# Transformer layer with forgetting attention, top-k sparse attention and gated feed-forward

A Trainium2 kernel in Tile, and a series of changes to it. Each change is traced through the code, then its result is given.

The kernel splits float32 operands into a high and a low float32r part, so that each projection is three matmuls per 128-row slice accumulated in PSUM. `project` builds the tiles `Q1`, `K1`, `Q2`, `K2` and `V` for a pair of heads one step ahead of `head`, which computes scores in `S`, a softmax in `p`, transposes through `T` and an output in `O`, for the forgetting branch and then for the sparse branch, whose masks `topk` leaves in `SM`. Head outputs, gates and the first branch's gated projection pass through the DRAM tiles `odr`, `gdr` and `mdr`; `branch` and its callback `emit_b` read them back, and the output projection, layer norms and feed-forward follow. Buffers come from tagged pools: a tile takes a slot at its first write, in code order within its tag, and the slot returns when its last reader is done. The framework generates the semaphore waits from these reads and writes.

## The reference

~~~python
import math
import jax, jax.numpy as jnp
from jax import lax
import numpy as np
D_MODEL = 1024
BATCH = 1
SEQ = 1024
DEPTH = 1
FOX_HEADS = 8
FOX_DIM = 64
FOX_W = FOX_HEADS * FOX_DIM
DSA_HEADS = 8
DSA_DIM = 64
DSA_W = DSA_HEADS * DSA_DIM
IDX_HEADS = 8
IDX_DIM = 64
TOPK_MAX = 256
D_FF = 2816
QB = 128
ALPHA = (2.0 * DEPTH) ** 0.25
BETA = (8.0 * DEPTH) ** -0.25
LN_EPS = 1e-5
NEG_INF = -1e30
IDX_SCALE = (IDX_HEADS ** -0.5) * (IDX_DIM ** -0.5)
IN_WIDTHS = (FOX_W, FOX_W, FOX_W, FOX_HEADS,
             DSA_W, DSA_W, DSA_W, IDX_HEADS * IDX_DIM, IDX_DIM, IDX_HEADS,
             D_MODEL, D_MODEL)
IN_SCALES = (1.0, 1.0, BETA, 1.0,
             1.0, 1.0, BETA, 1.0, 1.0, 1.0,
             1.0, 1.0)
N_IN = sum(IN_WIDTHS)
kernel_name = "fox_dsa_gated_hybrid_deepnorm"
def _layer_norm(x, g, b):
    xf = x.astype(jnp.float32)
    mu = jnp.mean(xf, axis=-1, keepdims=True)
    var = jnp.mean(jnp.square(xf - mu), axis=-1, keepdims=True)
    y = (xf - mu) * lax.rsqrt(var + LN_EPS)
    return (y * g.astype(jnp.float32) + b.astype(jnp.float32)).astype(x.dtype)
def _alibi_slopes(n_heads):
    h = jnp.arange(n_heads, dtype=jnp.float32)
    return jnp.exp2(-8.0 * (h + 1.0) / n_heads)
def _split_columns(proj):
    points = [int(p) for p in np.cumsum(IN_WIDTHS)[:-1]]
    return jnp.split(proj, points, axis=-1)
def _fox_attention(q, k, v, f_logit):
    B, L, H, dh = q.shape
    scale = dh ** -0.5
    c = jnp.cumsum(jax.nn.log_sigmoid(f_logit.astype(jnp.float32)), axis=1)
    c = jnp.transpose(c, (0, 2, 1))
    kpos = jnp.arange(L)
    def block(i):
        start = i * QB
        qb = lax.dynamic_slice_in_dim(q, start, QB, axis=1)
        cb = lax.dynamic_slice_in_dim(c, start, QB, axis=2)
        qpos = start + jnp.arange(QB)
        s = jnp.einsum('bqhd,bkhd->bhqk', qb, k).astype(jnp.float32) * scale
        s = s + (cb[..., None] - c[:, :, None, :])
        s = jnp.where(kpos[None, :] <= qpos[:, None], s, NEG_INF)
        p = jax.nn.softmax(s, axis=-1).astype(v.dtype)
        return jnp.einsum('bhqk,bkhd->bqhd', p, v)
    o = lax.map(block, jnp.arange(L // QB))
    return jnp.transpose(o, (1, 0, 2, 3, 4)).reshape(B, L, H * dh)
def _dsa_attention(q, k, v, iq, ik, iw):
    B, L, H, dh = q.shape
    scale = dh ** -0.5
    topk = min(TOPK_MAX, L // 4)
    slopes = _alibi_slopes(H)
    kpos = jnp.arange(L)
    gather = jax.vmap(lambda arr, idx: arr[idx])
    def block(i):
        start = i * QB
        qpos = start + jnp.arange(QB)
        iqb = lax.dynamic_slice_in_dim(iq, start, QB, axis=1)
        iwb = lax.dynamic_slice_in_dim(iw, start, QB, axis=1)
        rel = jax.nn.relu(jnp.einsum('bqhd,bkd->bqhk', iqb, ik).astype(jnp.float32))
        score = jnp.einsum('bqh,bqhk->bqk', iwb.astype(jnp.float32) * IDX_SCALE, rel)
        score = jnp.where(kpos[None, None, :] <= qpos[None, :, None], score, NEG_INF)
        _, idx = lax.top_k(score, topk)
        kg = gather(k, idx)
        vg = gather(v, idx)
        qb = lax.dynamic_slice_in_dim(q, start, QB, axis=1)
        dist = (qpos[None, :, None] - idx).astype(jnp.float32)
        s = jnp.einsum('bqhd,bqkhd->bhqk', qb, kg).astype(jnp.float32) * scale
        s = s - slopes[None, :, None, None] * dist[:, None]
        s = jnp.where((dist >= 0.0)[:, None], s, NEG_INF)
        p = jax.nn.softmax(s, axis=-1).astype(v.dtype)
        return jnp.einsum('bhqk,bqkhd->bqhd', p, vg)
    o = lax.map(block, jnp.arange(L // QB))
    return jnp.transpose(o, (1, 0, 2, 3, 4)).reshape(B, L, H * dh)
def setup_inputs(seed: int = 0) -> dict:
    key = jax.random.key(seed)
    keys = jax.random.split(key, 32)
    f32 = jnp.float32
    def nrm(k, shape, fan_in, scale=1.0):
        return jax.random.normal(k, shape, f32) * (scale * fan_in ** -0.5)
    x = jax.random.normal(keys[0], (BATCH, SEQ, D_MODEL), f32)
    in_keys = jax.random.split(keys[1], len(IN_WIDTHS))
    w_in = jnp.concatenate(
        [nrm(kk, (DEPTH, D_MODEL, w), D_MODEL, s)
         for kk, w, s in zip(in_keys, IN_WIDTHS, IN_SCALES)], axis=-1)
    b_forget = jax.random.uniform(keys[2], (DEPTH, FOX_HEADS), f32, 1.0, 6.0)
    w_branch_a = nrm(keys[3], (DEPTH, FOX_W, D_MODEL), FOX_W)
    w_branch_b = nrm(keys[4], (DEPTH, DSA_W, D_MODEL), DSA_W)
    w_out = nrm(keys[5], (DEPTH, D_MODEL, D_MODEL), D_MODEL, BETA)
    ln1_g = 1.0 + 0.02 * jax.random.normal(keys[6], (DEPTH, D_MODEL), f32)
    ln1_b = 0.02 * jax.random.normal(keys[7], (DEPTH, D_MODEL), f32)
    w_ffn_in = nrm(keys[8], (DEPTH, D_MODEL, 2 * D_FF), D_MODEL, BETA)
    w_ffn_out = nrm(keys[9], (DEPTH, D_FF, D_MODEL), D_FF, BETA)
    ln2_g = 1.0 + 0.02 * jax.random.normal(keys[10], (DEPTH, D_MODEL), f32)
    ln2_b = 0.02 * jax.random.normal(keys[11], (DEPTH, D_MODEL), f32)
    return {"x": x, "w_in": w_in, "b_forget": b_forget,
            "w_branch_a": w_branch_a, "w_branch_b": w_branch_b, "w_out": w_out,
            "ln1_g": ln1_g, "ln1_b": ln1_b,
            "w_ffn_in": w_ffn_in, "w_ffn_out": w_ffn_out,
            "ln2_g": ln2_g, "ln2_b": ln2_b}
def reference(x, w_in, b_forget, w_branch_a, w_branch_b, w_out,
              ln1_g, ln1_b, w_ffn_in, w_ffn_out, ln2_g, ln2_b):
    B, L, D = x.shape
    for l in range(DEPTH):
        proj = x @ w_in[l]
        (fq, fk, fv, f_logit, dq, dk, dv, iq, ik, iw, g_a, g_b) = _split_columns(proj)
        o_a = _fox_attention(fq.reshape(B, L, FOX_HEADS, FOX_DIM),
                             fk.reshape(B, L, FOX_HEADS, FOX_DIM),
                             fv.reshape(B, L, FOX_HEADS, FOX_DIM),
                             f_logit + b_forget[l])
        o_b = _dsa_attention(dq.reshape(B, L, DSA_HEADS, DSA_DIM),
                             dk.reshape(B, L, DSA_HEADS, DSA_DIM),
                             dv.reshape(B, L, DSA_HEADS, DSA_DIM),
                             iq.reshape(B, L, IDX_HEADS, IDX_DIM), ik, iw)
        merged = (jax.nn.sigmoid(g_a) * (o_a @ w_branch_a[l])
                  + jax.nn.sigmoid(g_b) * (o_b @ w_branch_b[l]))
        x = _layer_norm(ALPHA * x + merged @ w_out[l], ln1_g[l], ln1_b[l])
        gate, up = jnp.split(x @ w_ffn_in[l], 2, axis=-1)
        ffn = (jax.nn.silu(gate) * up) @ w_ffn_out[l]
        x = _layer_norm(ALPHA * x + ffn, ln2_g[l], ln2_b[l])
    return x
_drawn_inputs = setup_inputs
def setup_inputs(seed=0):
    import zlib
    import numpy as np
    out = dict(_drawn_inputs(seed))
    spreads = {}
    factors = {'ln1_g': 2.732, 'ln1_b': 2.854, 'ln2_g': 2.926, 'ln2_b': 2.83}
    for name, (base, spread) in spreads.items():
        noise = np.random.default_rng([zlib.crc32(name.encode()), seed]).standard_normal(out[name].shape)
        drawn = base * np.exp(spread * noise) if base else spread * noise
        out[name] = __import__('jax').numpy.asarray(drawn.astype(out[name].dtype))
    for name, factor in factors.items():
        out[name] = (out[name] * factor).astype(out[name].dtype)
    return out
~~~

## The kernel

This version passes the check below.

~~~python
from contextlib import ExitStack
import concourse.bass as bass
import concourse.tile as tile
from concourse import mybir
from concourse._compat import with_exitstack
F32 = mybir.dt.float32
F32R = mybir.dt.float32r
BF = mybir.dt.bfloat16
I32 = mybir.dt.int32
AF = mybir.ActivationFunctionType
OP = mybir.AluOpType
AX = mybir.AxisListType
PS = bass.MemoryType.PSUM
DR = bass.MemoryType.DRAM
L = 1024
D = 1024
KT = 8
H = 8
NB = 8
FC = 22
ALPHA = 2.0 ** 0.25
LN_EPS = 1e-5
NEG = -1e30
SENT = -3e38
IDX_SCALE = (8 ** -0.5) * (64 ** -0.5)
NMM, NT = 2, 1
C_FQ, C_FK, C_FV, C_DQ, C_DK, C_DV, C_IQ, C_GA, C_GB, C_MISC = 0, 4, 8, 12, 16, 20, 24, 28, 36, 44
@with_exitstack
def trunk_kernel(ctx: ExitStack, tc: tile.TileContext, xT, xn, wt, wbr, wout, wfi, wfo,
                 lnp, bf, alq, alk, out):
    nc = tc.nc
    te, dve, act, pool, sp = nc.tensor, nc.vector, nc.scalar, nc.gpsimd, nc.sync
    def open_pool(name, bufs=1, **kw):
        s = ExitStack()
        p = s.enter_context(tc.tile_pool(name=name, bufs=bufs, reuse_waits="tile", **kw))
        return p, s
    cst, _c = open_pool("cst")
    ctx.enter_context(_c)
    dram, _d = open_pool("dram", space=DR)
    ctx.enter_context(_d)
    xm, _x = open_pool("xm")
    ctx.enter_context(_x)
    wp, _w = open_pool("wp")
    ctx.enter_context(_w)
    def f(ap):
        return ap.bitcast(F32)
    jp = wp.tile([128, 128], I32, name="jp", tag="wraw", bufs=2)
    pool.iota(jp, pattern=[[1, 128]], base=0, channel_multiplier=-1)
    identf = cst.tile([128, 128], F32, name="identf")
    dve.tensor_scalar(identf, jp, 0.0, None, op0=OP.is_equal)
    identb = cst.tile([128, 128], BF, name="identb")
    dve.tensor_copy(identb, identf)
    cmask = cst.tile([128, 128], BF, name="cmask")
    dve.tensor_scalar(cmask, jp, 0.0, NEG, op0=OP.is_gt, op1=OP.mult)
    sgn = cst.tile([128, 6, 8], F32, name="sgn")
    wab = cst.tile([128, 6, 8], F32, name="wab")
    epsb = cst.tile([128, 1], F32, name="epsb")
    dve.memset(epsb, LN_EPS)
    def load_w(src, hi=None, lo=None):
        raw = wp.tile([128, 1024], F32, name="wraw", tag="wraw", bufs=2)
        sp.dma_start(raw, src)
        if hi is None:
            hi = wp.tile([128, 1024], F32R, name="whi", tag="whi", bufs=2)
            lo = wp.tile([128, 1024], F32R, name="wlo", tag="wlo", bufs=2)
        act.activation(hi, raw, AF.Copy)
        pool.tensor_tensor(lo, raw, f(hi), op=OP.subtract)
        return hi, lo
    def mm3(ps, terms):
        n = len(terms)
        for i, (ah, al, bh, bl) in enumerate(terms):
            te.matmul(ps, ah, bh, start=(i == 0), stop=False)
            te.matmul(ps, al, bh, start=False, stop=False)
            te.matmul(ps, ah, bl, start=False, stop=(i == n - 1))
    XH = [xm.tile([128, KT, 512], F32R, name=f"xh{h}", tag="x", bufs=4) for h in range(2)]
    XL = [xm.tile([128, KT, 512], F32R, name=f"xl{h}", tag="x", bufs=4) for h in range(2)]
    def proj_half(ps, w, half, m=128, c0=0, n=512):
        hi, lo = w
        mm3(ps, [(hi[:, k * 128:k * 128 + m], lo[:, k * 128:k * 128 + m],
                  XH[half][:, k, c0:c0 + n], XL[half][:, k, c0:c0 + n]) for k in range(KT)])
    psA, _psA = open_pool("psA", space=PS)
    def ps_mm():
        return psA.tile([128, 512], F32, name="mm", tag="mm", bufs=NMM)
    def ps_s():
        return psA.tile([128, 2, 512], F32, name="S", tag="S", bufs=2)
    odr = [dram.tile([4, 128, L], F32, name=f"odr{b}") for b in range(2)]
    gdr = [dram.tile([8, 128, L], F32, name=f"gdr{b}") for b in range(2)]
    mdr = dram.tile([8, 128, L], F32, name="mdr")
    fbd = dram.tile([H, 8, L], F32, name="fbd")
    ald = dram.tile([H, 2, L], F32, name="ald")
    alkd = dram.tile([2, L], F32, name="alkd")
    mk, _mk = open_pool("mk")
    SM = {i: mk.tile([128, 128 * (i + 1)], F32, name=f"sm{i}") for i in range(2, 8)}
    stk, _stk = open_pool("stk")
    idx, _idx = open_pool("idx")
    rawm = wp.tile([128, 1024], F32, name="wraw", tag="wraw", bufs=2)
    sp.dma_start(rawm, wt[C_MISC])
    for k in range(KT):
        xr = idx.tile([128, L], F32, name="xr", tag="t4", bufs=4)
        sp.dma_start(xr, xT[k])
        for h in range(2):
            s = slice(h * 512, h * 512 + 512)
            act.activation(XH[h][:, k, :], xr[:, s], AF.Copy)
            dve.tensor_tensor(XL[h][:, k, :], xr[:, s], f(XH[h][:, k, :]), op=OP.subtract)
        if k == 0:
            whm = wp.tile([128, 1024], F32R, name="whi", tag="whi", bufs=2)
            wlm = wp.tile([128, 1024], F32R, name="wlo", tag="wlo", bufs=2)
            act.activation(whm, rawm, AF.Copy)
            pool.tensor_tensor(wlm, rawm, f(whm), op=OP.subtract)
    ik1 = idx.tile([128, L], F32R, name="ik1")
    ik2 = idx.tile([128, L], F32R, name="ik2")
    iwT = idx.tile([8, L], F32, name="iwT")
    bft = cst.tile([128, 1], F32, name="bft")
    sp.dma_start(bft[32:40], bf)
    z = idx.tile([128, L], F32, name="z", tag="t4", bufs=4)
    for h in range(2):
        s = slice(h * 512, h * 512 + 512)
        ps = ps_mm()
        proj_half(ps, (whm, wlm), h)
        act.activation(ik1[64:128, s], ps[64:128], AF.Copy)
        dve.tensor_tensor(ik2[64:128, s], ps[64:128], f(ik1[64:128, s]), op=OP.subtract)
        act.activation(iwT[0:8, s], ps[0:8], AF.Copy, scale=IDX_SCALE)
        dve.tensor_scalar(z[32:40, s], ps[32:40], bft[32:40], None, op0=OP.add)
    sp.dma_start(f(ik1[0:64]), f(ik1[64:128]))
    sp.dma_start(f(ik2[0:64]), f(ik2[64:128]))
    pw = psA.tile([128, 6, 8], F32, name="pw", tag="T", bufs=NT)
    for b in range(6):
        te.transpose(pw[:, b, :], iwT[0:8, (b + 2) * 128:(b + 3) * 128], identf[0:8, 0:8])
    act.activation(wab, pw, AF.Abs)
    act.activation(sgn, pw, AF.Sign)
    R = slice(32, 40)
    def t4(name):
        return idx.tile([128, L], F32, name=name, tag="t4", bufs=4)
    e = t4("e")
    act.activation(e[R], z[R], AF.Abs)
    act.activation(e[R], e[R], AF.Exp, scale=-1.0)
    u = t4("u")
    dve.tensor_scalar(u[R], e[R], 1.0, None, op0=OP.add)
    ln = t4("ln")
    act.activation(ln[R], u[R], AF.Ln)
    dve.scalar_tensor_tensor(e[R], u[R], 1.0, e[R], op0=OP.subtract, op1=OP.subtract)
    act.activation(u[R], ln[R], AF.Exp, scale=-1.0)
    dve.tensor_tensor(e[R], e[R], u[R], op=OP.mult)
    dve.tensor_tensor(ln[R], ln[R], e[R], op=OP.subtract)
    dve.scalar_tensor_tensor(z[R], z[R], 0.0, ln[R], op0=OP.min, op1=OP.subtract)
    one = idx.tile([128, 128], F32, name="one")
    dve.memset(one, 1.0)
    cs = e
    for b in range(NB):
        s = slice(b * 128, b * 128 + 128)
        dve.tensor_tensor_scan(cs[R, s], one[R], z[R, s], 0.0, op0=OP.mult, op1=OP.add)
    tot = cst.tile([128, NB], F32, name="tot")
    off = cst.tile([128, NB], F32, name="off")
    dve.tensor_copy(tot[R], cs[R].rearrange("p (b t) -> p b t", b=NB)[:, :, 127])
    dve.tensor_tensor_scan(off[R], one[R, :NB], tot[R], 0.0, op0=OP.mult, op1=OP.add)
    dve.tensor_tensor(off[R], off[R], tot[R], op=OP.subtract)
    dve.tensor_tensor(cs[R].rearrange("p (b t) -> p b t", b=NB),
                      cs[R].rearrange("p (b t) -> p b t", b=NB),
                      off[R][:, :, None].to_broadcast([8, NB, 128]), op=OP.add)
    rr = [idx.tile([128, L], F32R, name=f"rr{i}", tag="t4", bufs=4) for i in range(2)]
    act.activation(rr[0][R], cs[R], AF.Copy)
    dve.tensor_tensor(rr[1][R], cs[R], f(rr[0][R]), op=OP.subtract)
    sp.dma_start(fbd[:, 0, :], f(rr[0][R]))
    sp.dma_start(fbd[:, 1, :], f(rr[1][R]))
    r2 = [idx.tile([128, L], F32R, name=f"r2{i}", tag="t4", bufs=4) for i in range(2)]
    for i in range(2):
        act.activation(r2[i][R], f(rr[i][R]), AF.Copy, scale=-1.0)
        sp.dma_start(fbd[:, 6 + i, :], f(r2[i][R]))
    on = idx.tile([128, L], F32R, name="on", tag="t4", bufs=4)
    act.activation(on[R], cs[R], AF.Copy, scale=0.0, bias=1.0)
    for r in (2, 3, 4, 5):
        sp.dma_start(fbd[:, r, :], f(on[R]))
    ar = idx.tile([128, L], F32, name="ar", tag="t4", bufs=4)
    sp.dma_start(ar[0:16], alq)
    sp.dma_start(ar[32:34], alk)
    arr = idx.tile([128, L], F32R, name="arr", tag="t4", bufs=4)
    act.activation(arr[0:16], ar[0:16], AF.Copy)
    act.activation(arr[32:34], ar[32:34], AF.Copy)
    sp.dma_start(ald.rearrange("h r t -> (h r) t"), f(arr[0:16]))
    sp.dma_start(alkd, f(arr[32:34]))
    for c in range(4):
        w = load_w(wt[C_IQ + c])
        iq = [idx.tile([128, 768], F32R, name="iq", tag="iq", bufs=4) for _ in range(2)]
        for q, (half, c0, n, d0) in enumerate(((0, 256, 256, 0), (1, 0, 512, 256))):
            ps = ps_mm()
            proj_half(ps[:, :n], w, half, c0=c0, n=n)
            for a in range(2):
                src = ps[a * 64:a * 64 + 64, :n]
                t = iq[a][:, d0:d0 + n]
                act.activation(t[0:64], src, AF.Copy)
                dve.tensor_tensor(t[64:128], src, f(t[0:64]), op=OP.subtract)
        for a in range(2):
            h = 2 * c + a
            for i in range(2, 8):
                n = 128 * (i + 1)
                nch = 1 if n <= 512 else 2
                m = n // nch
                S = ps_s()
                lq = iq[a][:, (i - 2) * 128:(i - 1) * 128]
                for x in range(nch):
                    te.matmul(S[:, x, :m], lq, ik1[:, x * m:x * m + m], start=True, stop=False)
                    te.matmul(S[:, x, :m], lq, ik2[:, x * m:x * m + m], start=False, stop=True)
                r = idx.tile([128, L], F32, name="r", tag="r", bufs=3)
                rv = r[:, :n].rearrange("p (a b) -> p a b", a=nch)
                act.activation(rv, S[:, :nch, :m], AF.Relu, scale=wab[:, i - 2, h:h + 1])
                if h == 0:
                    dve.tensor_scalar(SM[i], r[:, :n], sgn[:, i - 2, h:h + 1], None, op0=OP.mult)
                else:
                    dve.scalar_tensor_tensor(SM[i], r[:, :n], sgn[:, i - 2, h:h + 1], SM[i],
                                             op0=OP.mult, op1=OP.add)
    for i in range(2, 8):
        dg = SM[i][:, i * 128:]
        pool.affine_select(dg, dg, pattern=[[-1, 128]], base=0, channel_multiplier=1,
                           compare_op=OP.is_ge, fill=NEG)
    _idx.close()
    def topk(i):
        for _ in range(32):
            m8 = mk.tile([128, 8], F32, name="m8", tag="m8", bufs=2)
            dve.max(m8, SM[i])
            dve.match_replace(SM[i], m8, SM[i], SENT)
        dve.tensor_scalar(SM[i], SM[i], SENT, NEG, op0=OP.not_equal, op1=OP.mult)
    at, _at = open_pool("at")
    def gate(br, c):
        w = load_w(wt[(C_GA, C_GB)[br] + c])
        for h in range(2):
            ps = ps_mm()
            proj_half(ps, w, h)
            g = at.tile([128, 512], F32, name="g", tag="g", bufs=3)
            act.activation(g, ps, AF.Tanh, scale=0.5)
            sp.dma_start(gdr[br][c, :, h * 512:h * 512 + 512], g)
    def project(br, pr):
        qc, kc, vc = ((C_FQ, C_FK, C_FV), (C_DQ, C_DK, C_DV))[br]
        T = [[stk.tile([128, L], F32R, name=nm, tag=nm, bufs=3) for nm in ("Q1", "K1", "Q2", "K2")]
             for _ in range(2)]
        w = load_w(wt[qc + pr])
        for h in range(2):
            s = slice(h * 512, h * 512 + 512)
            ps = ps_mm()
            proj_half(ps, w, h)
            for a in range(2):
                Q1 = T[a][0]
                src = ps[a * 64:a * 64 + 64]
                act.activation(Q1[0:64, s], src, AF.Copy, scale=0.125)
                dve.scalar_tensor_tensor(Q1[64:128, s], src, 0.125, f(Q1[0:64, s]),
                                         op0=OP.mult, op1=OP.subtract)
        w = load_w(wt[kc + pr])
        for h in range(2):
            s = slice(h * 512, h * 512 + 512)
            ps = ps_mm()
            proj_half(ps, w, h)
            for a in range(2):
                K1, K2 = T[a][1], T[a][3]
                src = ps[a * 64:a * 64 + 64]
                act.activation(K1[0:64, s], src, AF.Copy)
                dve.tensor_tensor(K2[0:64, s], src, f(K1[0:64, s]), op=OP.subtract)
        for a in range(2):
            hd = 2 * pr + a
            Q1, K1, Q2, K2 = T[a]
            sp.dma_start(f(Q2[0:64]), f(Q1[0:64]))
            sp.dma_start(f(K1[64:128]), f(K1[0:64]))
            if br == 0:
                sp.dma_start(f(Q2[64:68]), fbd[hd, 0:4])
                sp.dma_start(f(K2[64:68]), fbd[hd, 4:8])
            else:
                sp.dma_start(f(Q2[64:66]), ald[hd])
                sp.dma_start(f(K2[64:66]), alkd)
        V = [at.tile([128, NB, 128], F32R, name="V", tag="V", bufs=3) for _ in range(2)]
        w = load_w(wt[vc + pr])
        for h in range(2):
            ps = ps_mm()
            proj_half(ps, w, h)
            vT = at.tile([128, 512], F32, name="vT", tag="g", bufs=3)
            act.activation(vT, ps, AF.Copy)
            tv = ps_mm().rearrange("p (t c) -> p t c", t=4)
            for t in range(4):
                te.transpose(tv[:, t, :], vT[:, t * 128:t * 128 + 128], identf)
            for a in range(2):
                src = tv[:, :, a * 64:a * 64 + 64]
                hv = V[a][:, h * 4:h * 4 + 4, 0:64]
                act.activation(hv, src, AF.Copy)
                dve.tensor_tensor(V[a][:, h * 4:h * 4 + 4, 64:128], src, f(hv), op=OP.subtract)
        return [t + [v] for t, v in zip(T, V)]
    def head(br, hd, Q1, K1, Q2, K2, V):
        nb = 4 if br == 0 else 2
        for G in range(4):
            P = []
            for i in (2 * G, 2 * G + 1):
                n = 128 * (i + 1)
                nn = max(n, 256)
                nch = 1 if n <= 512 else 2
                m = nn // nch
                S = ps_s()
                qs = slice(i * 128, i * 128 + 128)
                diag = br == 0 or i < 2
                d0 = i * 128 - (nch - 1) * m
                for x in range(nch):
                    ks = slice(x * m, x * m + m)
                    te.matmul(S[:, x, :m], Q1[:, qs], K1[:, ks], start=True, stop=False)
                    if diag and x == nch - 1:
                        te.matmul(S[:, x, d0:d0 + 128], identb, cmask, start=False, stop=False)
                    te.matmul(S[:, x, :m], Q2[:64 + nb, qs], K2[:64 + nb, ks], start=False, stop=True)
                m = n // nch
                Sv = S[:, :nch, :m]
                p = at.tile([128, L], F32, name="p", tag="p", bufs=4)[:, :n]
                pv = p.rearrange("p (a b) -> p a b", a=nch)
                st = at.tile([128, 4], F32, name="st", tag="st", bufs=6)
                if diag:
                    dve.tensor_reduce(st[:, 1:2], Sv, axis=AX.XY, op=OP.max, negate=True)
                    act.activation(pv, Sv, AF.Exp, bias=st[:, 1:2], accum_out=st[:, 2:3])
                else:
                    dve.tensor_tensor_reduce(pv, Sv, SM[i].rearrange("p (a b) -> p a b", a=nch), 1.0, SENT,
                                             op0=OP.add, op1=OP.max, accum_out=st[:, 0:1])
                    dve.tensor_scalar(st[:, 1:2], st[:, 0:1], -1.0, None, op0=OP.mult)
                    act.activation(p, p, AF.Exp, bias=st[:, 1:2], accum_out=st[:, 2:3])
                dve.reciprocal(st[:, 3:4], st[:, 2:3])
                pool.tensor_scalar(p, p, st[:, 3:4], 1.0, op0=OP.mult, op1=OP.mult)
                P.append(p)
            O = psA.tile([128, 256], F32, name="O", tag="O", bufs=1)
            for y in range(G + 1):
                T = psA.tile([128, 512], F32, name="T", tag="T", bufs=NT)
                ph = at.tile([128, 512], F32R, name="ph", tag="ph", bufs=4)
                pl = at.tile([128, 512], F32R, name="pl", tag="pl", bufs=3)
                last = y == G
                blocks = [(1, 0, 0), (2, 0, 1), (3, 1, 1)] if last else \
                    [(0, 0, 0), (1, 0, 1), (2, 1, 0), (3, 1, 1)]
                if last:
                    blocks = [(2, 0, 0), (3, 0, 1), (1, 1, 1)]
                    c = 128
                    pool.memset(f(ph[:, 0:128]), 0.0)
                    pool.memset(f(pl[:, 0:128]), 0.0)
                else:
                    c = 0
                for s, jj, qq in blocks:
                    j = 2 * y + jj
                    te.transpose(T[:, s * 128:s * 128 + 128], P[qq][:, j * 128:j * 128 + 128], identf)
                act.activation(ph[:, c:], T[:, c:], AF.Copy)
                dve.tensor_tensor(pl[:, c:], T[:, c:], f(ph[:, c:]), op=OP.subtract)
                for jj in range(2):
                    j = 2 * y + jj
                    r0 = ((1 - jj) if last else jj) * 256
                    te.matmul(O, V[:, j, :], ph[:, r0:r0 + 256], start=(j == 0), stop=False)
                    te.matmul(O, V[:, j, :], pl[:, r0:r0 + 256], start=False, stop=(last and jj == 1))
            tmp = at.tile([64, 256], F32, name="tmp", tag="tmp", bufs=1)
            act.activation(tmp, O[64:128], AF.Copy)
            o = at.tile([64, 256], F32, name="o", tag="o", bufs=3)
            dve.tensor_tensor(o, O[0:64], tmp, op=OP.add)
            r0 = (hd % 2) * 64
            sp.dma_start(odr[br][hd // 2, r0:r0 + 64, G * 256:G * 256 + 256], o)
    def branch(br, psum, emit):
        bp, _bp = open_pool(f"bp{br}")
        oh, ol = [], []
        for k in range(4):
            raw = bp.tile([128, L], F32, name="oraw", tag="oraw", bufs=2)
            sp.dma_start(raw, odr[br][k])
            oh.append(bp.tile([128, L], F32R, name=f"oh{k}"))
            ol.append(bp.tile([128, L], F32R, name=f"ol{k}"))
            act.activation(oh[k], raw, AF.Copy)
            dve.tensor_tensor(ol[k], raw, f(oh[k]), op=OP.subtract)
        for c in range(8):
            if c % 2 == 0:
                wh, wl = load_w(wbr[br, c // 2])
            g = bp.tile([128, L], F32, name="g", tag="g", bufs=2)
            sp.dma_start(g, gdr[br][c])
            ps = psum()
            for h in range(2):
                s = slice(h * 512, h * 512 + 512)
                b0 = (c % 2) * 512
                mm3(ps[:, h, :], [(wh[:, b0 + k * 128:b0 + k * 128 + 128], wl[:, b0 + k * 128:b0 + k * 128 + 128],
                                   oh[k][:, s], ol[k][:, s]) for k in range(4)])
            dve.scalar_tensor_tensor(g.rearrange("p (a b) -> p a b", a=2), g.rearrange("p (a b) -> p a b", a=2),
                                     1.0, ps, op0=OP.add, op1=OP.mult)
            emit(c, g, bp)
        _bp.close()
    gates = [(br, c) for br in range(2) for c in range(8)]
    ngate = (3, 3, 3, 3, 1, 1, 1, 1)
    unit = [project(0, 0)]
    for n in range(8):
        br, pr = divmod(n, 4)
        if n < 7:
            unit.append(project(*divmod(n + 1, 4)))
        if n == 4:
            for i in range(2, 8):
                topk(i)
        for a in range(2):
            head(br, 2 * pr + a, *unit[n][a])
        for _ in range(ngate[n]):
            gate(*gates.pop(0))
    _at.close()
    _stk.close()
    _mk.close()
    wo, _wo = open_pool("wo")
    WOH, WOL = [], []
    for k in range(KT):
        WOH.append(wo.tile([128, D], F32R, name=f"woh{k}"))
        WOL.append(wo.tile([128, D], F32R, name=f"wol{k}"))
    MH = [xm.tile([128, KT, 512], F32R, name=f"mh{h}", tag="x", bufs=4) for h in range(2)]
    ML = [xm.tile([128, KT, 512], F32R, name=f"ml{h}", tag="x", bufs=4) for h in range(2)]
    def emit_b(c, g, bp):
        m = bp.tile([128, L], F32, name="m", tag="m", bufs=1)
        sp.dma_start(m, mdr[c])
        pool.tensor_tensor(g, g, m, op=OP.add)
        for h in range(2):
            s = slice(h * 512, h * 512 + 512)
            act.activation(MH[h][:, c], g[:, s], AF.Copy, scale=0.5)
            dve.scalar_tensor_tensor(ML[h][:, c], g[:, s], 0.5, f(MH[h][:, c]), op0=OP.mult, op1=OP.subtract)
    branch(0, ps_s, lambda c, g, bp: sp.dma_start(mdr[c], g))
    branch(1, ps_s, emit_b)
    for k in range(KT):
        load_w(wout[k * 128:k * 128 + 128], WOH[k], WOL[k])
    _psA.close()
    fin, _fin = open_pool("fin", side="right")
    ctx.enter_context(_fin)
    Y = [fin.tile([128, D], F32, name=f"y{t}") for t in range(NB)]
    for t in range(NB):
        sp.dma_start(Y[t], xn[t * 128:t * 128 + 128])
    def ln_vec(i):
        v = fin.tile([128, D], F32, name=f"ln{i}", tag=f"ln{i % 2}")
        sp.dma_start(v, lnp[i:i + 1].to_broadcast([128, D]))
        return v
    def layer_norm(y, g, b):
        bs = fin.tile([128, 2, 6], F32, name="bs", tag="bs", bufs=2)
        for h in range(2):
            dve.bn_stats(bs[:, h, :], y[:, h * 512:h * 512 + 512])
        mv = fin.tile([128, 6], F32, name="mv", tag="mv", bufs=2)
        dve.bn_aggr(mv[:, 0:2], bs)
        act.activation(mv[:, 2:3], mv[:, 1:2], AF.Sqrt, bias=epsb)
        dve.reciprocal(mv[:, 3:4], mv[:, 2:3])
        dve.tensor_scalar(mv[:, 4:5], mv[:, 1:2], LN_EPS, mv[:, 3:4], op0=OP.add, op1=OP.mult)
        dve.scalar_tensor_tensor(mv[:, 5:6], mv[:, 4:5], -0.5, mv[:, 3:4], op0=OP.mult, op1=OP.mult)
        dve.scalar_tensor_tensor(mv[:, 4:5], mv[:, 5:6], 1.5, mv[:, 3:4], op0=OP.add, op1=OP.mult)
        dve.tensor_scalar(y, y, mv[:, 0:1], mv[:, 4:5], op0=OP.subtract, op1=OP.mult)
        dve.tensor_tensor(y, y, g, op=OP.mult)
        pool.tensor_tensor(y, y, b, op=OP.add)
    psB, _psB = open_pool("psB", space=PS)
    g1, b1 = ln_vec(0), ln_vec(1)
    X1H, X1L = [], []
    for half in range(2):
        X1H.append(xm.tile([128, KT, 512], F32R, name=f"x1h{half}", tag="x", bufs=4))
        X1L.append(xm.tile([128, KT, 512], F32R, name=f"x1l{half}", tag="x", bufs=4))
        for t in range(half * 4, half * 4 + 4):
            c0 = t * 128 - half * 512
            ps = psB.tile([128, 2, 512], F32, name="ob", tag="ob", bufs=2)
            for n in range(2):
                ns = slice(n * 512, n * 512 + 512)
                mm3(ps[:, n, :], [(MH[half][:, k, c0:c0 + 128], ML[half][:, k, c0:c0 + 128],
                                   WOH[k][:, ns], WOL[k][:, ns]) for k in range(KT)])
            yv = Y[t].rearrange("p (a b) -> p a b", a=2)
            dve.scalar_tensor_tensor(yv, yv, ALPHA, ps, op0=OP.mult, op1=OP.add)
            layer_norm(Y[t], g1, b1)
        for t in range(half * 4, half * 4 + 4):
            c0 = t * 128 - half * 512
            for q in range(2):
                tp = psB.tile([128, 4, 128], F32, name="tp", tag="tp", bufs=2)
                for k in range(4):
                    te.transpose(tp[:, k, :], Y[t][:, (q * 4 + k) * 128:(q * 4 + k) * 128 + 128], identf)
                hv = X1H[half][:, q * 4:q * 4 + 4, c0:c0 + 128]
                act.activation(hv, tp, AF.Copy)
                dve.tensor_tensor(X1L[half][:, q * 4:q * 4 + 4, c0:c0 + 128], tp, f(hv), op=OP.subtract)
            pool.tensor_scalar(Y[t], Y[t], ALPHA, 1.0, op0=OP.mult, op1=OP.mult)
    _wo.close()
    _psB.close()
    ff, _ff = open_pool("ff")
    psC, _psC = open_pool("psC", space=PS)
    XH[:] = X1H
    XL[:] = X1L
    GRP = 2
    g2, b2 = ln_vec(2), ln_vec(3)
    def ffn_in(c):
        wg = load_w(wfi[c])
        wu = load_w(wfi[FC + c])
        hh = ff.tile([128, L], F32R, name="hh", tag="hh", bufs=GRP + 2)
        hl = ff.tile([128, L], F32R, name="hl", tag="hl", bufs=GRP + 2)
        for h in range(2):
            s = slice(h * 512, h * 512 + 512)
            pg = psC.tile([128, 512], F32, name="pg", tag="pg", bufs=2)
            proj_half(pg, wg, h)
            pu = psC.tile([128, 512], F32, name="pu", tag="pu", bufs=2)
            proj_half(pu, wu, h)
            sg = ff.tile([128, 512], F32, name="sg", tag="sg", bufs=3)
            act.activation(sg, pg, AF.Silu)
            dve.tensor_tensor(sg, pu, sg, op=OP.mult)
            act.activation(hh[:, s], sg, AF.Copy)
            pool.tensor_tensor(hl[:, s], sg, f(hh[:, s]), op=OP.subtract)
        oh = ff.tile([128, D], F32R, name="foh", tag="foh", bufs=GRP + 1)
        ol = ff.tile([128, D], F32R, name="fol", tag="fol", bufs=GRP + 1)
        load_w(wfo[c * 128:c * 128 + 128], oh, ol)
        return hh, hl, oh, ol
    def ffn_out(hs, last):
        for t in range(NB):
            ts = slice(t * 128, t * 128 + 128)
            ps = psC.tile([128, 2, 512], F32, name="po", tag="po", bufs=2)
            for n in range(2):
                ns = slice(n * 512, n * 512 + 512)
                mm3(ps[:, n, :], [(hh[:, ts], hl[:, ts], oh[:, ns], ol[:, ns]) for hh, hl, oh, ol in hs])
            yv = Y[t].rearrange("p (a b) -> p a b", a=2)
            dve.tensor_tensor(yv, ps, yv, op=OP.add)
            if last:
                layer_norm(Y[t], g2, b2)
                sp.dma_start(out[t * 128:t * 128 + 128], Y[t])
    prev = None
    for gr in range(FC // GRP):
        hs = [ffn_in(gr * GRP + i) for i in range(GRP)]
        if prev is not None:
            ffn_out(prev, False)
        prev = hs
    ffn_out(prev, True)
    _psC.close()
    _ff.close()
def _layout(i):
    import numpy as np
    def chunks(w):
        k, n = w.shape
        return w.reshape(k // 128, 128, n // 128, 128).transpose(2, 1, 0, 3)
    x = np.asarray(i["x"])[0]
    w = np.asarray(i["w_in"])[0]
    misc = np.zeros((1024, 128), w.dtype)
    misc[:, 0:8] = w[:, 3656:3664]
    misc[:, 32:40] = w[:, 1536:1544]
    misc[:, 64:128] = w[:, 3592:3656]
    tr = np.concatenate([w[:, 0:1536], w[:, 1544:3080], w[:, 3080:3592], w[:, 3664:5712], misc], axis=1)
    wt = chunks(tr).reshape(-1, 128, 1024)
    wbr = np.stack([chunks(np.asarray(i[n])[0]) for n in ("w_branch_a", "w_branch_b")])
    wbr = wbr.reshape(2, 4, 2, 128, 512).transpose(0, 1, 3, 2, 4).reshape(2, 4, 128, 1024)
    wfi = chunks(np.asarray(i["w_ffn_in"])[0]).reshape(-1, 128, 1024)
    lnp = np.stack([np.asarray(i[n])[0] for n in ("ln1_g", "ln1_b", "ln2_g", "ln2_b")])
    t = np.arange(1024, dtype=np.float32)
    alq = np.zeros((16, 1024), np.float32)
    for h in range(8):
        alq[2 * h] = -(2.0 ** -(h + 1)) * t
        alq[2 * h + 1] = 2.0 ** -(h + 1)
    alk = np.stack([np.ones(1024, np.float32), t])
    return {"xT": x.T, "xn": x, "wt": wt, "wbr": wbr, "wout": np.asarray(i["w_out"])[0],
            "wfi": wfi, "wfo": np.asarray(i["w_ffn_out"])[0], "lnp": lnp,
            "bf": np.asarray(i["b_forget"]).reshape(8, 1), "alq": alq, "alk": alk}
def kernel(**inputs):
    import numpy as _np
    import concourse.bacc as _bacc
    import concourse.tile as _tile
    from concourse import mybir as _mybir
    from concourse.bass_utils import run_bass_kernel_spmd as _run
    nc = _bacc.Bacc("TRN2", target_bir_lowering=False, num_devices=1)
    arrays, args = {}, {}
    for name, a in _layout(inputs).items():
        a = _np.ascontiguousarray(a)
        arrays[f"in_{name}_dram"] = a
        args[name] = nc.dram_tensor(f"in_{name}_dram", a.shape, _mybir.dt.from_np(a.dtype),
                                    kind="ExternalInput").ap()
    args["xT"] = args["xT"].rearrange("(k p) t -> k p t", p=128)
    o = nc.dram_tensor("out_0_dram", (1024, 1024), _mybir.dt.float32, kind="ExternalOutput").ap()
    with _tile.TileContext(nc) as tc:
        trunk_kernel(tc, **args, out=o)
    r = _run(nc, [arrays], core_ids=[0])
    return r.results[0]["out_0_dram"].reshape(1, 1024, 1024)
~~~

## The check

Each version is built for the chip and then run in the instruction-level simulator with its race detector on. The run must end, and the outputs must be finite and agree with the reference within bounds. A version can fail by a data race (a PSUM bank conflict among them), a semaphore race, a deadlock, NaN or inf, wrong values, a read of memory that it has not written, or a refusal by the build. The simulator fills memory that was never written with NaN and refuses most reads of bytes that still belong to an earlier tile. Tile gives a tile its slot at its first write; tiles of one tag take their slots in the order in which the code first writes them, while other ready work may be reordered; a deadlock over slots is found when the kernel is built.

## Change 1, to the kernel above

~~~diff
--- before.py
+++ after.py
@@ -23,7 +23,6 @@
 NEG = -1e30
 SENT = -3e38
 IDX_SCALE = (8 ** -0.5) * (64 ** -0.5)
-NMM, NT = 2, 1
 C_FQ, C_FK, C_FV, C_DQ, C_DK, C_DV, C_IQ, C_GA, C_GB, C_MISC = 0, 4, 8, 12, 16, 20, 24, 28, 36, 44
 @with_exitstack
 def trunk_kernel(ctx: ExitStack, tc: tile.TileContext, xT, xn, wt, wbr, wout, wfi, wfo,
@@ -79,7 +78,7 @@
                   XH[half][:, k, c0:c0 + n], XL[half][:, k, c0:c0 + n]) for k in range(KT)])
     psA, _psA = open_pool("psA", space=PS)
     def ps_mm():
-        return psA.tile([128, 512], F32, name="mm", tag="mm", bufs=NMM)
+        return psA.tile([128, 512], F32, name="mm", tag="mm", bufs=1)
     def ps_s():
         return psA.tile([128, 2, 512], F32, name="S", tag="S", bufs=2)
     odr = [dram.tile([4, 128, L], F32, name=f"odr{b}") for b in range(2)]
@@ -122,7 +121,7 @@
         dve.tensor_scalar(z[32:40, s], ps[32:40], bft[32:40], None, op0=OP.add)
     sp.dma_start(f(ik1[0:64]), f(ik1[64:128]))
     sp.dma_start(f(ik2[0:64]), f(ik2[64:128]))
-    pw = psA.tile([128, 6, 8], F32, name="pw", tag="T", bufs=NT)
+    pw = psA.tile([128, 6, 8], F32, name="pw", tag="T", bufs=2)
     for b in range(6):
         te.transpose(pw[:, b, :], iwT[0:8, (b + 2) * 128:(b + 3) * 128], identf[0:8, 0:8])
     act.activation(wab, pw, AF.Abs)
@@ -316,7 +315,7 @@
                 P.append(p)
             O = psA.tile([128, 256], F32, name="O", tag="O", bufs=1)
             for y in range(G + 1):
-                T = psA.tile([128, 512], F32, name="T", tag="T", bufs=NT)
+                T = psA.tile([128, 512], F32, name="T", tag="T", bufs=2)
                 ph = at.tile([128, 512], F32R, name="ph", tag="ph", bufs=4)
                 pl = at.tile([128, 512], F32R, name="pl", tag="pl", bufs=3)
                 last = y == G
~~~

The change removes the constants `NMM` and `NT` and writes literal slot counts in their place, one for tag `mm` and two for tag `T`. Two things are to be checked: whether every former use of `NMM` and `NT` now has a literal and the tags of `psA` fit in eight banks, and whether `vT` is filled and its `mm` tile released before `tv` takes the single `mm` slot.

`NMM` stood in `ps_mm`, and `NT` stood at `pw` and at `T`. Those three calls now read `bufs=1`, `bufs=2` and `bufs=2`, so both allocations of tag `T` agree. A PSUM partition has eight banks of 2 KiB, as the Trainium skill's page "PSUM — Partial Sum Buffer" states. `mm` takes one bank, `S` two slots of two banks, `T` two, and `O`, padded to a bank, one: 1 + 4 + 2 + 1 = 8.

In the V section `ps` has one reader, `act.activation(vT, ps, AF.Copy)`, which needs only a slot of tag `g`. The transposes into `tv` read `vT`, so the slot is empty when they start; copies into `V` free it again.

Earlier in `project(0, 1)`, `mm` can be held while the second `Q1` tile waits, since three `Q1` slots face four tiles. Head 0 releases one. Its PSUM tiles are `S`, `T` and `O`, and in tag `T` only `pw` precedes its own, so it finishes without `mm`, and that also frees the slots which the second `K1`, `Q2`, `K2` and `V` tiles wait for. Each later `project` waits in the same way for heads whose tiles are already built.

Verdict: it passes the check.

Result: the version passed the check.

## Change 2, on top of change 1

~~~diff
--- before.py
+++ after.py
@@ -23,6 +23,7 @@
 NEG = -1e30
 SENT = -3e38
 IDX_SCALE = (8 ** -0.5) * (64 ** -0.5)
+NMM, NT = 1, 2
 C_FQ, C_FK, C_FV, C_DQ, C_DK, C_DV, C_IQ, C_GA, C_GB, C_MISC = 0, 4, 8, 12, 16, 20, 24, 28, 36, 44
 @with_exitstack
 def trunk_kernel(ctx: ExitStack, tc: tile.TileContext, xT, xn, wt, wbr, wout, wfi, wfo,
@@ -269,7 +270,7 @@
             proj_half(ps, w, h)
             vT = at.tile([128, 512], F32, name="vT", tag="g", bufs=3)
             act.activation(vT, ps, AF.Copy)
-            tv = ps_mm().rearrange("p (t c) -> p t c", t=4)
+            tv = psA.tile([128, 4, 128], F32, name="tv", tag="T", bufs=2)
             for t in range(4):
                 te.transpose(tv[:, t, :], vT[:, t * 128:t * 128 + 128], identf)
             for a in range(2):
~~~

The change defines `NMM` and `NT` again and, in `project`, allocates `tv` from tag `T` with two slots instead of through `ps_mm`. Two things are to be checked: whether `tv` keeps the shape and bank footprint that its transposes and the other tiles of tag `T` require, and whether `tv`'s first write depends on no `head` call whose `T` tiles come later in the tag's order.

`tv` is `[128, 4, 128]` in F32, which is 4 x 128 x 4 = 2048 bytes per partition, one bank like `T`; `pw` is smaller and padded to a bank. All three ask for two slots. `tv[:, t, :]` is the same 128 columns as in the rearranged tile of the version it starts from, so the footprint holds.

`project(0, 1)` is written before head 0, so in tag `T` its two `tv` tiles precede head 0's first `T`. Tag `Q1` has three slots: `project(0, 0)` takes two, and the first head of `project(0, 1)` the third. The second head's `Q1` needs a fourth, which head 0's last score matmul, at `i` = 7, is the first to free.

Until then the Q section's first `ps` has an unread half and keeps the one `mm` slot, so the V section's `ps`, `vT` and `tv` cannot be written. Head 0 fills four `p` slots with `i` = 0 to 3. Releasing them takes transposes into `T`, which stand behind `tv`. At `i` = 4 it stops, `Q1` stays held, and the circle is closed.

Verdict: it deadlocks.

Result: the version deadlocked.

~~~text
DeadlockException: Deadlock detected!
Tile whi_1301 (needed by I-1303, InstActivation from kernel.py::65) is waiting for a slot of tag 'whi' (without tag= or offset=, a tile's tag is its name) of pool 'wp' (bufs=2); all of that tag's slots are held by whi_1163, whi_1227.
Tile wraw_1931 (needed by I-1932, InstDMACopy from kernel.py::61) is waiting for a slot of tag 'wraw' (without tag= or offset=, a tile's tag is its name) of pool 'wp' (bufs=2); all of that tag's slots are held by wraw_1299, wraw_1869.
Tile mm_1196 (needed by I-1197, InstMatmult from kernel.py::71) is waiting for a slot of tag 'mm' (without tag= or offset=, a tile's tag is its name) of pool 'psA' (bufs=1); all of that tag's slots are held by mm_1167.
[cut]
~~~

## Change 3, to the kernel above

~~~diff
--- before.py
+++ after.py
@@ -23,7 +23,7 @@
 NEG = -1e30
 SENT = -3e38
 IDX_SCALE = (8 ** -0.5) * (64 ** -0.5)
-NMM, NT = 2, 1
+NMM, NT = 2, 2
 C_FQ, C_FK, C_FV, C_DQ, C_DK, C_DV, C_IQ, C_GA, C_GB, C_MISC = 0, 4, 8, 12, 16, 20, 24, 28, 36, 44
 @with_exitstack
 def trunk_kernel(ctx: ExitStack, tc: tile.TileContext, xT, xn, wt, wbr, wout, wfi, wfo,
@@ -80,8 +80,8 @@
     psA, _psA = open_pool("psA", space=PS)
     def ps_mm():
         return psA.tile([128, 512], F32, name="mm", tag="mm", bufs=NMM)
-    def ps_s():
-        return psA.tile([128, 2, 512], F32, name="S", tag="S", bufs=2)
+    def ps_s(nch):
+        return psA.tile([128, nch, 512], F32, name="S", tag=f"S{nch}", bufs=1)
     odr = [dram.tile([4, 128, L], F32, name=f"odr{b}") for b in range(2)]
     gdr = [dram.tile([8, 128, L], F32, name=f"gdr{b}") for b in range(2)]
     mdr = dram.tile([8, 128, L], F32, name="mdr")
@@ -194,7 +194,7 @@
                 n = 128 * (i + 1)
                 nch = 1 if n <= 512 else 2
                 m = n // nch
-                S = ps_s()
+                S = ps_s(nch)
                 lq = iq[a][:, (i - 2) * 128:(i - 1) * 128]
                 for x in range(nch):
                     te.matmul(S[:, x, :m], lq, ik1[:, x * m:x * m + m], start=True, stop=False)
@@ -281,14 +281,14 @@
         return [t + [v] for t, v in zip(T, V)]
     def head(br, hd, Q1, K1, Q2, K2, V):
         nb = 4 if br == 0 else 2
-        for G in range(4):
+        for G in (3, 0, 2, 1):
             P = []
             for i in (2 * G, 2 * G + 1):
                 n = 128 * (i + 1)
                 nn = max(n, 256)
                 nch = 1 if n <= 512 else 2
                 m = nn // nch
-                S = ps_s()
+                S = ps_s(nch)
                 qs = slice(i * 128, i * 128 + 128)
                 diag = br == 0 or i < 2
                 d0 = i * 128 - (nch - 1) * m
@@ -385,6 +385,10 @@
         for _ in range(ngate[n]):
             gate(*gates.pop(0))
     _at.close()
+    _psA.close()
+    psB, _psB = open_pool("psB", space=PS)
+    def ps_b():
+        return psB.tile([128, 2, 512], F32, name="ob", tag="ob", bufs=3)
     _stk.close()
     _mk.close()
     wo, _wo = open_pool("wo")
@@ -402,11 +406,10 @@
             s = slice(h * 512, h * 512 + 512)
             act.activation(MH[h][:, c], g[:, s], AF.Copy, scale=0.5)
             dve.scalar_tensor_tensor(ML[h][:, c], g[:, s], 0.5, f(MH[h][:, c]), op0=OP.mult, op1=OP.subtract)
-    branch(0, ps_s, lambda c, g, bp: sp.dma_start(mdr[c], g))
-    branch(1, ps_s, emit_b)
+    branch(0, ps_b, lambda c, g, bp: sp.dma_start(mdr[c], g))
+    branch(1, ps_b, emit_b)
     for k in range(KT):
         load_w(wout[k * 128:k * 128 + 128], WOH[k], WOL[k])
-    _psA.close()
     fin, _fin = open_pool("fin", side="right")
     ctx.enter_context(_fin)
     Y = [fin.tile([128, D], F32, name=f"y{t}") for t in range(NB)]
@@ -430,7 +433,6 @@
         dve.tensor_scalar(y, y, mv[:, 0:1], mv[:, 4:5], op0=OP.subtract, op1=OP.mult)
         dve.tensor_tensor(y, y, g, op=OP.mult)
         pool.tensor_tensor(y, y, b, op=OP.add)
-    psB, _psB = open_pool("psB", space=PS)
     g1, b1 = ln_vec(0), ln_vec(1)
     X1H, X1L = [], []
     for half in range(2):
@@ -438,7 +440,7 @@
         X1L.append(xm.tile([128, KT, 512], F32R, name=f"x1l{half}", tag="x", bufs=4))
         for t in range(half * 4, half * 4 + 4):
             c0 = t * 128 - half * 512
-            ps = psB.tile([128, 2, 512], F32, name="ob", tag="ob", bufs=2)
+            ps = ps_b()
             for n in range(2):
                 ns = slice(n * 512, n * 512 + 512)
                 mm3(ps[:, n, :], [(MH[half][:, k, c0:c0 + 128], ML[half][:, k, c0:c0 + 128],
~~~

The change gives `T` two slots, splits `S` into one-slot tags `S1` and `S2`, reorders `head`'s loop over `G`, and moves the branch projections onto an earlier-opened `psB`. Two things are to be checked: whether the tags of `psA`, and later those of `psB`, fit in eight banks, and whether `head`'s groups are independent of their order and release each `S1` or `S2` slot before its reuse.

In `psA`, `mm` has two slots of one bank, `T` two, `S1` one slot of one bank, `S2` one slot of two banks, and `O` one bank: 2 + 2 + 1 + 2 + 1 = 8. `_psA.close()` now precedes the opening of `psB`. There `ob` takes three slots of two banks, and `tp`, at 2048 bytes, two slots of one: 6 + 2 = 8.

Each `G` builds its own `P` and `O`, reads `Q1` to `V` and `SM`, and stores columns `G * 256` to `G * 256 + 256` of `odr`, so groups share no result. The order gives `i` = 6, 7, 0, 1, 4, 5, 2, 3. `nch` is 1 up to `i` = 3 and 2 above, and `m` never exceeds 512, so every index fits its tile.

In `head`, an `S1` or `S2` tile is released once the exponential or `tensor_tensor_reduce` has written `p`; in the index scores, once the `Relu` has written `r`. With four `p` slots, the third group waits for the first group's transposes. Those need `T`, `ph`, `pl` and `O`, none of which waits for a later score tile, so each slot returns before reuse.

Verdict: it passes the check.

Result: the version passed the check.

## Change 4, to the kernel above

~~~diff
--- before.py
+++ after.py
@@ -23,7 +23,7 @@
 NEG = -1e30
 SENT = -3e38
 IDX_SCALE = (8 ** -0.5) * (64 ** -0.5)
-NMM, NT = 2, 1
+NMM, NT = 1, 2
 C_FQ, C_FK, C_FV, C_DQ, C_DK, C_DV, C_IQ, C_GA, C_GB, C_MISC = 0, 4, 8, 12, 16, 20, 24, 28, 36, 44
 @with_exitstack
 def trunk_kernel(ctx: ExitStack, tc: tile.TileContext, xT, xn, wt, wbr, wout, wfi, wfo,
~~~

The change sets `NMM` to one and `NT` to two, which moves one PSUM slot from tag `mm` to tag `T`. Two things are to be checked: whether the tags `mm`, `S`, `T` and `O` of `psA` together fit in eight banks, and whether each holder of the single `mm` slot, including the tile that feeds `vT`, can be released before the next `mm` tile's first write.

`mm` is `[128, 512]` F32, one bank, now with one slot. `S` has two slots of two banks. `pw` and `T` both take `bufs=NT`, so tag `T` has two banks, and `O` is padded to one. The sum is 1 + 4 + 2 + 1 = 8, all that PSUM has.

The miscellaneous projection's `ps` is drained into `ik1`, `ik2`, `iwT` and `z`. An index-query `ps` is drained into `iq`, whose four slots come back when the `S` matmuls have read them. A gate's `ps` goes into `g`, freed by its store to `gdr`. The `ps` that feeds `vT` is read once, by `act.activation(vT, ps, AF.Copy)`; the transposes into `tv` depend on `vT`, and the copies into `V` then drain `tv`.

Query, key and value tiles have three slots for two tiles per `project`, so a holder in `project(0, 1)` may wait for head 0. Head 0 needs `S`, `T` and `O` but no `mm` tile, and its `T` tiles follow only `pw`. It ends, a slot returns, and the `mm` holder drains. Each later `project` waits in the same way for heads whose tiles are already built.

Verdict: it passes the check.

Result: the version passed the check.

## Change 5, on top of change 1

~~~diff
--- before.py
+++ after.py
@@ -269,7 +269,7 @@
             proj_half(ps, w, h)
             vT = at.tile([128, 512], F32, name="vT", tag="g", bufs=3)
             act.activation(vT, ps, AF.Copy)
-            tv = ps_mm().rearrange("p (t c) -> p t c", t=4)
+            tv = psA.tile([128, 4, 128], F32, name="tv", tag="T", bufs=2)
             for t in range(4):
                 te.transpose(tv[:, t, :], vT[:, t * 128:t * 128 + 128], identf)
             for a in range(2):
~~~

The change allocates `tv` in `project` as a tile of tag `T` with two slots instead of a rearranged tile of tag `mm`. Two things are to be checked: whether the work ahead of `tv` in `project` can finish without a `head` call whose `T` tiles follow `tv` in tag order, and whether `tv`'s four blocks fill one bank laid out as the copies into `V` read it.

The driver calls `project(0, 0)`, then in step `n` = 0 `project(0, 1)`, and only then head 0. Tag `T` is therefore written in the order `pw`, two `tv`, two more `tv`, then head 0's `T` tiles. `project(0, 1)` starts with a query `ps` that feeds `Q1` of both its heads. `Q1` has three slots; two belong to `project(0, 0)` and its own first head takes the third.

The second `Q1` waits for head 0 to release one, so that `ps` stays live in the only `mm` slot. The next `mm` tile cannot be written, hence neither `vT` nor the third `tv`. Head 0 computes `p` for `i` = 0 to 3, using all four slots, and needs transposes into `T` to free them. Both `T` slots are empty, but the third `tv` must be written first. Head 0 cannot reach its last read of `Q1` at `i` = 7, and nothing in the circle moves.

The layout holds: four blocks of 128 floats are 2048 bytes, one bank, and `tv[:, :, a * 64:a * 64 + 64]` reads them as written. The build ends in a deadlock.

Verdict: it deadlocks.

Result: the version deadlocked.

~~~text
DeadlockException: Deadlock detected!
Tile whi_1301 (needed by I-1303, InstActivation from kernel.py::64) is waiting for a slot of tag 'whi' (without tag= or offset=, a tile's tag is its name) of pool 'wp' (bufs=2); all of that tag's slots are held by whi_1163, whi_1227.
Tile wraw_1931 (needed by I-1932, InstDMACopy from kernel.py::60) is waiting for a slot of tag 'wraw' (without tag= or offset=, a tile's tag is its name) of pool 'wp' (bufs=2); all of that tag's slots are held by wraw_1299, wraw_1869.
Tile mm_1196 (needed by I-1197, InstMatmult from kernel.py::70) is waiting for a slot of tag 'mm' (without tag= or offset=, a tile's tag is its name) of pool 'psA' (bufs=1); all of that tag's slots are held by mm_1167.
[cut]
~~~
